# A change to a kernel

A Trainium2 kernel in Tile. Each change is traced through the code before it is run; then its result is given, and at the end why.

## The inputs

From the reference program:

~~~python
D_MODEL = 1024
BATCH = 1
SEQ = 512
DEPTH = 2
GRID_W = 64
CTX_LEN = 256
N_MIXERS = 4
GROUP_WIDTH = D_MODEL // N_MIXERS
HEAD_DIM = 64
A_HEADS = GROUP_WIDTH // HEAD_DIM
A_KV_HEADS = A_HEADS // 2
WINDOW = 128
BLK = 128
B_HEADS = GROUP_WIDTH // HEAD_DIM
B_QK_DIM = HEAD_DIM // 2
C_HEADS = GROUP_WIDTH // HEAD_DIM
RET_CHUNK = 128
D_HEADS = GROUP_WIDTH // HEAD_DIM
NA_ROWS = 8
NA_COLS = 16
NA_QCB = 16
NA_KCB = 2 * NA_QCB
D_FF = 4 * D_MODEL
ROPE_BASE = 10000.0
EPS = 1e-6
NEG_INF = -1e30
IN_WIDTHS = (A_HEADS * HEAD_DIM, A_KV_HEADS * HEAD_DIM, A_KV_HEADS * HEAD_DIM,
             2 * B_HEADS * B_QK_DIM, 2 * B_HEADS * B_QK_DIM, B_HEADS * HEAD_DIM,
             C_HEADS * HEAD_DIM, C_HEADS * HEAD_DIM, C_HEADS * HEAD_DIM, C_HEADS * HEAD_DIM,
             D_HEADS * HEAD_DIM, D_HEADS * HEAD_DIM, D_HEADS * HEAD_DIM)
IN_WIDTH = sum(IN_WIDTHS)
kernel_name = 'hybrid_parallel_heads_dit_block'
~~~

The reference program's inputs, by name, type and shape:

~~~text
x: float32 [1, 512, 1024]
c: float32 [1, 1024]
ctx: float32 [1, 256, 1024]
c_ctx: float32 [1024]
w_mod: float32 [2, 1024, 6144]
b_mod: float32 [2, 6144]
norm1_g: float32 [2, 1024]
norm2_g: float32 [2, 1024]
w_in: float32 [2, 1024, 3072]
w_out: float32 [2, 1024, 1024]
a_qnorm_g: float32 [2, 64]
a_knorm_g: float32 [2, 64]
a_sink: float32 [2, 4]
b_qnorm_g: float32 [2, 32]
b_knorm_g: float32 [2, 32]
b_lambda_q1: float32 [2, 32]
b_lambda_k1: float32 [2, 32]
b_lambda_q2: float32 [2, 32]
b_lambda_k2: float32 [2, 32]
b_subln_g: float32 [2, 64]
c_decay_fwd: float32 [2, 4]
c_decay_bwd: float32 [2, 4]
c_gn_g: float32 [2, 64]
d_qnorm_g: float32 [2, 64]
d_knorm_g: float32 [2, 64]
d_rpb: float32 [2, 4, 15, 31]
w_mlp1: float32 [2, 1024, 4096]
w_mlp2: float32 [2, 4096, 1024]
~~~

## The kernel

This version passes the check below. Parts that the changes do not touch are left out, as marked.

~~~python
import math
from contextlib import ExitStack
import numpy as np
import concourse.bass as bass
import concourse.tile as tile
from concourse import mybir
from concourse._compat import with_exitstack
F32 = mybir.dt.float32
F32R = mybir.dt.float32r
AF = mybir.ActivationFunctionType
OP = mybir.AluOpType
PSUM = bass.MemoryType.PSUM
D = 1024
NX = 512
NC_ = 256
NT = NX + NC_
DEPTH = 2
DFF = 4096
EPS = 1e-6
NEG = -1e30
KC = 8
SRC_COLS = {'a_q': 0, 'a_k': 256, 'a_v': 384, 'b_q': 512, 'b_k': 768, 'b_v': 1024,
            'c_q': 1280, 'c_k': 1536, 'c_v': 1792, 'c_g': 2048, 'd_q': 2304, 'd_k': 2560, 'd_v': 2816}
def in_tiles():
    t = []
    def add(name, base, cols):
        t.append((name, [SRC_COLS[base] + c for c in cols]))
    r64 = list(range(64))
# ... lines 29 to 32 left out
    for g, parts in (('b', 'qkv'), ('c', 'qkvg'), ('d', 'qkv')):
# ... lines 34 to 37 left out
TILES = in_tiles()
TIDX = {n: i for i, (n, _) in enumerate(TILES)}
COLS = ['n1'] * 8 + ['n2'] * 8 + ['bm'] * 48 + ['aq', 'aqp', 'ak', 'akp', 'bq', 'bqp', 'bk', 'bkp', 'bs', 'cg', 'dq', 'dk']
CB = {'n1': 0, 'n2': 8, 'bm': 16}
for _i, _n in enumerate(COLS[64:]):
    CB[_n] = 64 + _i
NCOL = len(COLS)
LEAD = 0.25
MMB = 3
PTB = 2
PSB = 2
ZQ = 4
U3 = 22
MID = 9
PB = 4
PTS = 4
WR = 3
WB = 4
BOOST = 100
def weave(units, ins, ats, cost_in, cost_at, tail, lead, boost):
    n = len(units)
    ready = {}
    def fill_stream():
        for i, (x, u) in enumerate(units):
            g = ins[x](u)
            done = 0
            try:
                while True:
                    done += next(g)
                    yield i + min(done / cost_in[x], 0.99)
            except StopIteration as e:
                ready[i] = e.value
            yield i + 1.0
        if tail is not None:
            done = 0
            for c in tail:
                done += c
                yield n + done / 30e3
        while True:
            yield 1e9
    fs = fill_stream()
    pos = 0.0
    for i, (x, u) in enumerate(units):
        while i not in ready:
            pos = next(fs)
        done = 0
        g = ats[x](u, *ready[i])
        while True:
            with boost():
                c = next(g, None)
            if c is None:
                break
            done += c
            goal = i + 1 + min(done / cost_at[x], 1.0) + lead
            while pos < goal:
                pos = next(fs)
    if tail is not None:
        for _ in tail:
            pass
@with_exitstack
def body(ctx: ExitStack, tc, A):
    nc = tc.nc
    V, S, G, T, SY = nc.vector, nc.scalar, nc.gpsimd, nc.tensor, nc.sync
    cons = ctx.enter_context(tc.tile_pool(name="cons", bufs=1))
    main = ctx.enter_context(tc.tile_pool(name="main", bufs=1))
    wp = ctx.enter_context(tc.tile_pool(name="wp", bufs=2))
    pp = ctx.enter_context(tc.tile_pool(name="pp", bufs=1, space=PSUM))
    dr = ctx.enter_context(tc.tile_pool(name="dr", bufs=1, space=bass.MemoryType.DRAM))
    cnt = [0]
    def nm(p):
        cnt[0] += 1
        return f"{p}{cnt[0]}"
    def psmm():
        return pp.tile([128, 512], F32, name=nm("mm"), tag="mm", bufs=MMB)
    def pst():
        return pp.tile([128, 512], F32, name=nm("pt"), tag="pt", bufs=PTB)
    def pso():
        return pp.tile([128, 512], F32, name=nm("po"), tag="po", bufs=1)
    def pss():
        return pp.tile([128, 512], F32, name=nm("ps"), tag="ps", bufs=PSB)
    S.preload_act_table_set("natural_log_exp_and_others")
    ident = cons.tile([128, 128], F32, name="ident")
    SY.dma_start(out=ident, in_=A['ident'])
    gcols = {}
    for G, w in ((1, D), (2, 64), (4, 32)):
        t = cons.tile([128, G], F32, name=f"gcol{G}")
# ... lines 124 to 127 left out
    zcol = cons.tile([128, 1], F32, name="zcol")
    V.memset(zcol, 0.0)
    epsc = cons.tile([128, 1], F32, name="epsc")
    V.memset(epsc, EPS)
    colc = cons.tile([128, 2, NCOL], F32, name="colc")
    SY.dma_start(out=colc, in_=A['cols'])
    cc = cons.tile([128, 2, 8], F32, name="cc")
    SY.dma_start(out=cc, in_=A['cc'])
    rowb = cons.tile([128, 2, 12 + 128], F32, name="rowb")
    SY.dma_start(out=rowb, in_=A['rowb'])
    ce = cons.tile([128, 2, 8], F32, name="ce")
    S.activation(ce, cc, AF.Exp, scale=-1.0)
    V.tensor_scalar(ce, ce, 1.0, None, op0=OP.add)
    V.reciprocal(ce, ce)
    sil = cons.tile([128, 8, 2], F32, name="sil")
    V.tensor_tensor(sil.rearrange("p k v -> p v k"), ce, cc, op=OP.mult)
    sel2 = cons.tile([128, 2, 2], F32, name="sel2")
# ... lines 145 to 147 left out
    def rstd(ps, sq, n, G):
        J = n // 128
        st = ps[0][0][:, 0:J * G]
        for j in range(J):
            T.matmul(st[:, G * j:G * j + G], lhsT=sq[:, 128 * j:128 * j + 128], rhs=gcols[G], start=True, stop=True)
        e3 = cons.tile([128, 32], F32, name=nm("e3"), tag="rs", bufs=4)[:, 0:J * G]
        e4 = cons.tile([128, 32], F32, name=nm("e4"), tag="rs", bufs=4)[:, 0:J * G]
        S.activation(e3, st, AF.Ln, bias=epsc)
        S.activation(e3, e3, AF.Exp, scale=-0.5)
        V.scalar_tensor_tensor(e4, st, EPS, e3, op0=OP.add, op1=OP.mult)
        V.tensor_tensor(e4, e4, e3, op=OP.mult)
        V.scalar_tensor_tensor(e4, e4, -3.0, e3, op0=OP.add, op1=OP.mult)
        S.activation(sq[:, 0:n].rearrange("p (c r) -> p c r", r=128 // G), e4.unsqueeze(2).to_broadcast([128, J * G, 128 // G]), AF.Copy)
        for ap, s, l in ps:
            for j in range(l // 128):
                T.transpose(ap[:, 128 * j:128 * j + 128], sq[:, s + 128 * j:s + 128 * j + 128], ident)
    def split(src, hi, lo):
        S.activation(hi, src, AF.Copy)
        V.tensor_tensor(lo, src, hi.bitcast(F32), op=OP.subtract)
    def wload(src):
        res = []
        for c in range(0, 1024, 512):
            r = wp.tile([128, 512], F32, name=nm("wr"), tag="wr", bufs=WR)
            SY.dma_start(out=r, in_=src[:, c:c + 512])
            hi = wp.tile([128, 512], F32R, name=nm("wh"), tag="wh", bufs=WB)
            lo = wp.tile([128, 512], F32R, name=nm("wl"), tag="wl", bufs=WB)
            split(r, hi, lo)
            res.append((hi.rearrange("p (k m) -> p k m", m=128), lo.rearrange("p (k m) -> p k m", m=128)))
        return res
    xd = None
    def halves(n):
        r = [(0, 512)]
        if n > 512:
            r.append((512, n - 512))
        return r
    def drain(g):
        try:
            while True:
                next(g)
        except StopIteration as e:
            return e.value
    def gemm(w, act, n):
        outs = [(psmm()[:, :l], s, l) for s, l in halves(n)]
        for p, s, l in outs:
            for hf, (whi, wlo) in enumerate(w):
                for k in range(4):
                    ah, al = act[4 * hf + k]
                    T.matmul(p, lhsT=whi[:, k], rhs=ah[:, s:s + l], start=(hf + k == 0), stop=False)
                    T.matmul(p, lhsT=whi[:, k], rhs=al[:, s:s + l], start=False, stop=False)
                    T.matmul(p, lhsT=wlo[:, k], rhs=ah[:, s:s + l], start=False, stop=(4 * hf + k == 7))
                    if k % 2 == 1:
                        yield 6 * l * 0.43
        return outs
    def u3(p):
        return main.tile([128, 768], F32, name=nm(p), tag="u3", bufs=U3)
    def u3r(p):
        return main.tile([128, 768], F32R, name=nm(p), tag="u3", bufs=U3)
    def zq(pool):
        return pool.tile([128, 768], F32, name=nm("zq"), tag="zq", bufs=ZQ)
    def zm(pool):
        return pool.tile([128, 768], F32, name=nm("zm"), tag="zm", bufs=2)
    def mod_cols(L, modc, row, c0, n):
        p2 = pst()
        for j in range(n):
            T.transpose(p2[:, 2 * j:2 * j + 2], row[:, 128 * j:128 * j + 128], ident[0:2, 0:2])
        V.tensor_tensor(modc[:, c0:c0 + n, :], p2[:, 0:2 * n].rearrange("p (j v) -> p j v", v=2),
                        colc[:, L, 16 + c0:16 + c0 + n].unsqueeze(2).to_broadcast([128, n, 2]), op=OP.add)
    def mods_first(modc):
        for nb in range(8):
            p = psmm()
            for a, l in ((0, 768), (768, 768), (1536, 512)):
                r = main.tile([128, 768], F32, name=nm("w0"), tag="h", bufs=16)
                SY.dma_start(out=r[:, :l], in_=A['wmod0'][nb, :, a:a + l])
                for j in range(l // 256):
                    k = a // 256 + j
                    T.matmul(p[0:2, 0:256], lhsT=sil[:, k, :], rhs=r[:, 256 * j:256 * j + 256], start=(k == 0), stop=(k == 7))
            row = wp.tile([2, 512], F32, name=nm("mrow"), tag="wr", bufs=WR)
            S.activation(row[:, 0:256], p[0:2, 0:256], AF.Copy)
            mod_cols(0, modc, row, 2 * nb, 2)
    def mods_pe(L, modc, blocks):
        for nb in blocks:
            p = psmm()
            for k in range(8):
                r = wp.tile([128, 512], F32, name=nm("wr"), tag="wr", bufs=WR)
                SY.dma_start(out=r, in_=A['wmod'][L, nb, k // 2][:, 512 * (k % 2):512 * (k % 2) + 512])
                T.matmul(p[0:2, :], lhsT=sil[:, k, :], rhs=r, start=(k == 0), stop=(k == 7))
                yield 858
            row = wp.tile([2, 512], F32, name=nm("mrow"), tag="wr", bufs=WR)
            S.activation(row, p[0:2, :], AF.Copy)
            mod_cols(L, modc, row, 4 * nb, 4)
            yield 500
    def mods_dve(L, modc, blocks, pool):
        for nb in blocks:
            acc = pool.tile([128, 2, 512], F32, name=nm("acc"), tag="acc", bufs=2)
            for kk in range(4):
                r = pool.tile([128, 1024], F32, name=nm("wm"), tag="wm", bufs=2)
                SY.dma_start(out=r, in_=A['wmod'][L, nb, kk])
                r2 = r.rearrange("p (k m) -> p k m", m=512)
                for j in range(2):
                    k = 2 * kk + j
                    for v in range(2):
                        if k == 0:
                            V.tensor_scalar(acc[:, v], r2[:, j], sil[:, k, v:v + 1], None, op0=OP.mult)
                        else:
                            V.scalar_tensor_tensor(acc[:, v], r2[:, j], sil[:, k, v:v + 1], acc[:, v], op0=OP.mult, op1=OP.add)
                if kk < 3:
                    yield 0
            p = pst()
            for v in range(2):
                T.matmul(p[0:2, :], lhsT=sel2[:, v, :], rhs=acc[:, v], start=(v == 0), stop=(v == 1))
            row = wp.tile([2, 512], F32, name=nm("mrow"), tag="wr", bufs=WR)
            S.activation(row, p[0:2, :], AF.Copy)
            mod_cols(L, modc, row, 4 * nb, 4)
            yield 0
    def sqacc(pool, acc, xk, n, first):
        if first:
            S.activation(acc[:, :n], xk, AF.Square)
        else:
            sq = zq(pool)
            S.activation(sq[:, :n], xk, AF.Square)
            V.tensor_tensor(acc[:, :n], acc[:, :n], sq[:, :n], op=OP.add)
    def nacc():
        return u3("nacc")
    def norm(pool, acc, xt, n, gcol, modc, base):
        ps = [(pss()[:, :l], s, l) for s, l in halves(n)]
        rstd(ps, acc, n, 1)
        y = zm(pool)
        for p, s, l in ps:
            S.activation(y[:, s:s + l], p, AF.Copy)
        gs = cons.tile([128, 8, 2], F32, name=nm("gs"), tag="gs", bufs=2)
        V.tensor_scalar(gs, modc[:, base + 8:base + 16, :], 1.0, -0.5, op0=OP.add, op1=OP.mult)
        V.tensor_tensor(gs, gs, gcol.unsqueeze(2).to_broadcast([128, 8, 2]), op=OP.mult)
        h = []
        for k in range(KC):
            u = zq(pool)
            V.tensor_tensor(u[:, :n], xt(k)[:, :n], y[:, :n], op=OP.mult)
            for v, (s, l) in enumerate(halves(n)):
                V.tensor_scalar(u[:, s:s + l], u[:, s:s + l], gs[:, k, v:v + 1], modc[:, base + k, v:v + 1],
                                op0=OP.mult, op1=OP.add)
            hh = main.tile([128, 768], F32R, name=nm("hh"), tag="h", bufs=16)
            hl = main.tile([128, 768], F32R, name=nm("hl"), tag="h", bufs=16)
            split(u[:, :n], hh[:, :n], hl[:, :n])
            h.append((hh, hl))
        return h
    prev_x = None
    modcs = [cons.tile([128, 48, 2], F32, name=f"modc{L}") for L in range(DEPTH)]
    for L in range(DEPTH):
        last = L == DEPTH - 1
        nq = NX if last else NT
        lam_init = 0.8 - 0.6 * math.exp(-0.3 * L)
        cl = colc[:, L, :]
        rb = rowb[:, L, :]
        modc = modcs[L]
        att = ExitStack()
        ap_ = att.enter_context(tc.tile_pool(name=f"att{L}", bufs=1))
        if prev_x is None:
            xts = []
            for c in range(8):
                t = u3("x")
                SY.dma_start(out=t, in_=A['xT'][:, c, :])
                xts.append(t)
            xsrc = A['xT']
            mods_first(modc)
        else:
            xts = prev_x
            xsrc = xd
        if prev_x is None:
            acc1 = nacc()
            for k in range(KC):
                sqacc(ap_, acc1, xts[k], NT, k == 0)
        h = norm(ap_, acc1, lambda k: xts[k], NT, cl[:, 0:8], modc, 0)
        def col(n):
            return cl[:, CB[n]:CB[n] + 1]
        gsc = cons.tile([128, 12], F32, name=nm("gsc"), tag="gsc", bufs=2)
        GI = {}
# ... lines 323 to 327 left out
        lt = cons.tile([128, 64], F32, name=nm("lt"), tag="lt", bufs=2)
        ls = cons.tile([128, 3], F32, name=nm("ls"), tag="ls", bufs=2)
# ... lines 330 to 334 left out
        nlam = cons.tile([128, 1], F32, name=nm("nlam"), tag="nlam", bufs=2)
        V.tensor_scalar(nlam, ls[:, 2:3], -1.0, None, op0=OP.mult)
        lg = cons.tile([128, 8], F32, name=nm("lg"), tag="lg", bufs=2)
        lsg_emit(nc, cons, nm, rb[:, 4:12], lg)
        nlg = cons.tile([128, 8], F32, name=nm("nlg"), tag="nlg", bufs=2)
        V.tensor_scalar(nlg, lg, -1.0, None, op0=OP.mult)
        of = [None] * 8
        def oft(c):
            of[c] = u3("of")
            return of[c]
        def inproj(name, n):
            return (yield from gemm(wload(A['win'][L, TIDX[name]]), h, n))
        def perm(ap):
            return ap[:, 0:512].rearrange("p (b r c) -> p r b c", b=4, r=8, c=16)
        def nat(ap):
            return ap.rearrange("p (r b c) -> p r b c", b=4, r=8, c=16)
        def hltile(nn):
            return u3r(nn)
        def ropetab(kind, gc, gp):
            t = ap_.tile([128, 2, 512], F32, name=nm("rt"), tag="grp", bufs=3)
            SY.dma_start(out=t, in_=A['rope' + kind])
            V.tensor_scalar(t[:, 0], t[:, 0], gc, None, op0=OP.mult)
            V.tensor_scalar(t[:, 1], t[:, 1], gp, None, op0=OP.mult)
            return t
        def qk(name, n, G, tab=None, gc=None, mask=None, permute=False):
            ps = yield from inproj(name, n)
            sq, t = zq(ap_), zq(ap_)
            for p, s, l in ps:
                if permute and s == 0:
                    S.activation(perm(sq), nat(p), AF.Square)
                else:
                    S.activation(sq[:, s:s + l], p, AF.Square)
            for p, s, l in ps:
                if tab is not None and s == 0:
                    sh = zq(ap_)
                    V.stream_shuffle(sh[:, 0:512], p, mask)
                    V.tensor_tensor(t[:, 0:512], p, tab[:, 0], op=OP.mult)
                    V.tensor_tensor(sh[:, 0:512], sh[:, 0:512], tab[:, 1], op=OP.mult)
                    V.tensor_tensor(t[:, 0:512], t[:, 0:512], sh[:, 0:512], op=OP.add)
                elif permute and s == 0:
                    S.activation(perm(t), nat(p), AF.Copy, scale=gc)
                else:
                    S.activation(t[:, s:s + l], p, AF.Copy, scale=gc)
            yield 0
            rstd(ps, sq, n, G)
            yield n * 1.7
            for p, s, l in ps:
                V.tensor_tensor(t[:, s:s + l], t[:, s:s + l], p, op=OP.mult)
            hi, lo = hltile("qh"), hltile("ql")
            split(t[:, :n], hi[:, :n], lo[:, :n])
            yield 0
            return hi, lo
        def vt(name, permute=False):
            ps = yield from inproj(name, NT)
            raw = zq(ap_)
            for p, s, l in ps:
                if permute and s == 0:
                    S.activation(perm(raw), nat(p), AF.Copy)
                else:
                    S.activation(raw[:, s:s + l], p, AF.Copy)
            vv = ap_.tile([128, 2, 6, 128], F32R, name=nm("vv"), tag="v", bufs=2)
            for s, l in halves(NT):
                p = pst()
                j0, nj = s // 128, l // 128
                for j in range(nj):
                    T.transpose(p[:, 128 * j:128 * j + 128], raw[:, s + 128 * j:s + 128 * j + 128], ident)
                pv = p[:, :l].rearrange("p (j h c) -> p h j c", h=2, c=64)
                split(pv, vv[:, :, j0:j0 + nj, 0:64], vv[:, :, j0:j0 + nj, 64:128])
                yield l
            return vv
        def mm3(out, lh, ll, rh, rl, start, stop):
            T.matmul(out, lhsT=lh, rhs=rh, start=start, stop=False)
            T.matmul(out, lhsT=lh, rhs=rl, start=False, stop=False)
            T.matmul(out, lhsT=ll, rhs=rh, start=False, stop=stop)
        def pvmm(po, c0, l, vv, hh, t, ph, pl, start, stop):
            if stop:
                T.matmul(po[0:64, c0:c0 + l], lhsT=vv[:, hh, t, 0:64], rhs=pl, start=False, stop=False)
            T.matmul(po[:, c0:c0 + l], lhsT=vv[:, hh, t], rhs=ph, start=start, stop=stop)
            if not stop:
                T.matmul(po[0:64, c0:c0 + l], lhsT=vv[:, hh, t, 0:64], rhs=pl, start=False, stop=False)
        def evac_t(po, l):
            ev = ap_.tile([64, 512], F32, name=nm("ev"), tag="PT", bufs=PTS)
            S.activation(ev[:, :l], po[64:128, :l], AF.Copy)
            return ev
        def ptile():
            return ap_.tile([128, 768], F32, name=nm("P"), tag="P", bufs=PB)
        def smalls():
            return cons.tile([128, 16], F32, name=nm("sm"), tag="sm", bufs=8)
        def ptt():
            return (ap_.tile([128, 512], F32R, name=nm("pth"), tag="PT", bufs=PTS),
                    ap_.tile([128, 512], F32R, name=nm("ptl"), tag="PT", bufs=PTS))
        def rowmax(dst, src, init, acc):
            V.tensor_tensor_reduce(dst, src, zcol.to_broadcast([128, src.shape[-1]]), 1.0, init, OP.add, OP.max, acc)
        def band_pair(items, sinks):
# ... lines 429 to 435 left out
            for i, (n, q, k, mask) in enumerate(items):
                win = [] if n >= 4 else [t for t in (n - 1, n, n + 1) if 0 <= t < 4]
                w = 128 * len(win)
                P = ptile()
# ... lines 440 to 465 left out
        def grptile():
            return ap_.tile([128, 1024], F32, name=nm("gp"), tag="grp", bufs=3)
        def in_a(_):
            tabq, tabk = ropetab('A', GI['aq'], GI['aqp']), ropetab('A', GI['ak'], GI['akp'])
            k = yield from qk('ak', NT, 2, tabk, GI['ak'], m16)
            v = yield from vt('av')
            q = []
            for r in range(2):
                q.append((yield from qk(f'aq{r}', nq, 2, tabq, GI['aq'], m16)))
            return q, k, v
# ... lines 476 to 509 left out
        def headnorm(raw, n):
            sq = zm(ap_)
            S.activation(sq[:, :n], raw[:, :n], AF.Square)
            ps = [(pss()[:, :l], s, l) for s, l in halves(n)]
            rstd(ps, sq, n, 2)
            return ps
        def in_b(u):
            if u == 0:
                tabs['b'] = ropetab('B', GI['bq'], GI['bqp']), ropetab('B', GI['bk'], GI['bkp'])
            tabq, tabk = tabs['b']
            k = yield from qk(f'bk{u}', NT, 4, tabk, GI['bk'], m8)
            v = yield from vt(f'bv{u}')
            q = yield from qk(f'bq{u}', nq, 4, tabq, GI['bq'], m8)
            return q, k, v
        def at_b(u, q, k, v):
            vv = v
            raw = oft(2 + u)
            for hh in range(2):
# ... lines 528 to 537 left out
                for n2 in range(nblk // 2):
# ... lines 539 to 541 left out
                    for n in (2 * n2, 2 * n2 + 1):
# ... lines 543 to 548 left out
                        for j in range(2):
                            P = ptile()
# ... lines 551 to 585 left out
        def cqk(name, n, sc):
            ps = yield from inproj(name, n)
            t = zq(ap_)
            for p, s, l in ps:
                S.activation(t[:, s:s + l], p, AF.Copy, scale=sc)
            hi, lo = hltile("cqh"), hltile("cql")
            split(t[:, :n], hi[:, :n], lo[:, :n])
            return hi, lo
        def in_c(u):
            k = yield from cqk(f'ck{u}', NT, 1.0)
            v = yield from vt(f'cv{u}')
            q = yield from cqk(f'cq{u}', nq, 0.125)
            ps = yield from inproj(f'cg{u}', nq)
            gt, ge = u3("gt"), zq(ap_)
            for p, s, l in ps:
# ... lines 601 to 607 left out
        def at_c(u, q, k, v, gt):
            vv = v
            raw = oft(4 + u)
            for hh in range(2):
# ... lines 612 to 615 left out
                tx = ap_.tile([128, 2, 512], F32, name=nm("tx"), tag="grp", bufs=3)
                SY.dma_start(out=tb[:, 0:896], in_=A['dd'][:, 0:896])
                SY.dma_start(out=tx.rearrange("p t i -> p (t i)"), in_=A['dd'][:, 896:1920])
                tn = zm(ap_)
# ... lines 620 to 626 left out
                for t in range(2):
                    tw = zm(ap_)
# ... lines 629 to 633 left out
                for part in range(1 if last else 2):
# ... lines 635 to 638 left out
                    for i, t in enumerate(kts):
# ... lines 640 to 647 left out
                        P = ptile()
# ... lines 649 to 658 left out
        def in_d(u):
            k = yield from qk(f'dk{u}', NT, 2, None, GI['dk'], None, True)
            v = yield from vt(f'dv{u}', True)
            q = yield from qk(f'dq{u}', nq, 2, None, GI['dq'], None, True)
            return q, k, v
# ... lines 664 to 714 left out
        units = [('a', 0), ('b', 0), ('b', 1), ('c', 0), ('c', 1), ('d', 0), ('d', 1)]
        ins = {'a': in_a, 'b': in_b, 'c': in_c, 'd': in_d}
        ats = {'a': at_a, 'b': at_b, 'c': at_c, 'd': at_d}
        per = (7800 if not last else 5200)
        cost_in = {'a': 4.2 * per, 'b': 3.2 * per, 'c': 4.1 * per, 'd': 3.2 * per}
        cost_at = {x: (c if not last else c * .82) for x, c in {'a': 38e3, 'b': 21e3, 'c': 19e3, 'd': 21e3}.items()}
        weave(units, ins, ats, cost_in, cost_at, mods_pe(0, modc, range(4, 12)) if L == 0 else None, LEAD, lambda: tc.high_priority(offset=BOOST))
        att.close()
        mlp = ExitStack()
        mp = mlp.enter_context(tc.tile_pool(name=f"mlp{L}", bufs=1))
        osp = []
        for c in range(8):
            hi = main.tile([128, 768], F32R, name=nm("oh"), tag="h", bufs=16)
            lo = main.tile([128, 768], F32R, name=nm("ol"), tag="h", bufs=16)
            split(of[c][:, :nq], hi[:, :nq], lo[:, :nq])
            osp.append((hi, lo))
        xts = [None] * 8
        acc2 = nacc()
        for m in range(8):
            xr = u3("xr")
            SY.dma_start(out=xr[:, :nq], in_=xsrc[:, m, :nq])
            ps = drain(gemm(wload(A['wout'][L, m]), osp, nq))
            xts[m] = u3("x")
            for v, (p, s, l) in enumerate(ps):
                V.scalar_tensor_tensor(xts[m][:, s:s + l], p, modc[:, 16 + m, v:v + 1], xr[:, s:s + l],
                                       op0=OP.mult, op1=OP.add)
            sqacc(mp, acc2, xts[m][:, :nq], nq, m == 0)
        h2 = norm(mp, acc2, lambda k: xts[k], nq, cl[:, 8:16], modc, 24)
        if not last:
            xd = dr.tile([128, 8, 768], F32, name="xd")
        md = mods_dve(L + 1, modcs[L + 1], range(12), mp) if not last else iter(())
        for Q in range(4):
            mid = []
            for f in range(8):
                ps = drain(gemm(wload(A['w1'][L, 8 * Q + f]), h2, nq))
                next(md, None)
                r = zq(mp)
# ... lines 752 to 754 left out
                hi = u3r("mh")
                lo = mp.tile([128, 768], F32R, name=nm("ml"), tag="mid", bufs=MID)
# ... lines 757 to 759 left out
            for m in range(8):
                ps = drain(gemm(wload(A['w2'][L, Q, m]), mid, nq))
                next(md, None)
                for v, (p, s, l) in enumerate(ps):
                    xx = xts[m][:, s:s + l]
                    V.scalar_tensor_tensor(xx, p, modc[:, 40 + m, v:v + 1], xx, op0=OP.mult, op1=OP.add)
                if Q == 3:
                    if not last:
                        if m == 0:
                            acc1 = nacc()
                        sqacc(mp, acc1, xts[m][:, :], NT, m == 0)
                    if last:
                        SY.dma_start(out=A['out'][:, m, :], in_=xts[m][:, 0:512])
                    else:
                        SY.dma_start(out=xd[:, m, :], in_=xts[m][:, :])
        prev_x = xts
        for _ in md:
            pass
        mlp.close()
def lsg_emit(nc, pool, nm, src, dst):
    V, S = nc.vector, nc.scalar
    n = src.shape[-1]
    def t(p):
        return pool.tile([128, n], F32, name=nm(p), tag="lsg", bufs=8)
    e, s, q, r = t("le"), t("ls"), t("lq"), t("lr")
    V.tensor_scalar(s, src, -1.0, None, op0=OP.mult)
    V.tensor_tensor(s, s, src, op=OP.min)
    S.activation(e, s, AF.Exp)
    V.tensor_scalar(s, e, 2.0, None, op0=OP.add)
    V.reciprocal(s, s)
    V.tensor_tensor(s, s, e, op=OP.mult)
    V.tensor_tensor(q, s, s, op=OP.mult)
    terms = 9
    V.memset(r, 2.0 / (2 * terms + 1))
    for i in range(terms - 1, -1, -1):
        V.tensor_tensor(r, r, q, op=OP.mult)
        V.tensor_scalar(r, r, 2.0 / (2 * i + 1), None, op0=OP.add)
    V.tensor_tensor(r, r, s, op=OP.mult)
    V.tensor_scalar(s, src, 0.0, None, op0=OP.min)
    V.tensor_tensor(dst, s, r, op=OP.subtract)
def _consts():
# ... lines 801 to 804 left out
    def rope(dh, reps):
# ... lines 806 to 816 left out
        return np.ascontiguousarray(np.stack([np.tile(cos, (reps, 1)), np.tile(sin, (reps, 1))], 1))
# ... lines 818 to 829 left out
def _dbias_index():
    bad = 15 * 31
    qr, qc = np.arange(128) // 16, np.arange(128) % 16
    def blk(n, t):
        kr, kc = np.arange(128) // 16, np.arange(128) % 16 + 16 * t
        qcol = qc + 16 * n
        cs = np.clip(qcol - 8, 0, 48)
        dr = kr[None, :] - qr[:, None] + 7
        dc = np.clip(kc[None, :] - qcol[:, None] + 15, 0, 30)
        ok = (kc[None, :] >= cs[:, None]) & (kc[None, :] < cs[:, None] + 16)
        return np.where(ok, dr * 31 + dc, bad)
    return np.concatenate([blk(0, 0), blk(0, 1), blk(1, 0), blk(1, 1), blk(1, 2), blk(3, 2), blk(3, 3)], 1)
def _pack(inp):
# ... lines 843 to 859 left out
    w1 = g['w_mlp1'].reshape(DEPTH, 8, 128, 32, 128).transpose(0, 3, 2, 1, 4)
    a['w1'] = np.ascontiguousarray(w1).reshape(DEPTH, 32, 128, 1024)
    w2 = g['w_mlp2'].reshape(DEPTH, 4, 8, 128, 8, 128).transpose(0, 1, 4, 3, 2, 5)
    a['w2'] = np.ascontiguousarray(w2).reshape(DEPTH, 4, 8, 128, 1024)
    wm = g['w_mod'].reshape(DEPTH, 4, 2, 128, 12, 512).transpose(0, 4, 1, 3, 2, 5)
    a['wmod'] = np.ascontiguousarray(wm).reshape(DEPTH, 12, 4, 128, 1024)
    w0 = g['w_mod'][0, :, :2048].reshape(8, 128, 8, 256).transpose(2, 1, 0, 3)
    a['wmod0'] = np.ascontiguousarray(w0).reshape(8, 128, 2048)
    cols = np.zeros((128, DEPTH, NCOL), f)
    def part(n):
        half = n // 4
        i = np.arange(n)
        return (i // (2 * half)) * 2 * half + (i % (2 * half) + half) % (2 * half)
    for l in range(DEPTH):
# ... lines 874 to 876 left out
        for n, src, d in (('aq', 'a_qnorm_g', 64), ('ak', 'a_knorm_g', 64), ('bq', 'b_qnorm_g', 32), ('bk', 'b_knorm_g', 32)):
            v = g[src][l]
            cols[:, l, CB[n]] = np.tile(v, 128 // d)
            cols[:, l, CB[n + 'p']] = np.tile(v[part(d)], 128 // d)
        for n, src in (('bs', 'b_subln_g'), ('cg', 'c_gn_g'), ('dq', 'd_qnorm_g'), ('dk', 'd_knorm_g')):
            cols[:, l, CB[n]] = np.tile(g[src][l], 2)
    a['cols'] = cols
    row = np.concatenate([g['a_sink'], g['c_decay_fwd'], g['c_decay_bwd'], g['b_lambda_q1'], g['b_lambda_k1'],
                          g['b_lambda_q2'], g['b_lambda_k2']], 1)
# ... lines 886 to 891 left out
def kernel(**inputs):
# ... lines 893 to 895 left out
    arrays, A = {}, {}
    for n, a in _pack(inputs).items():
        a = np.ascontiguousarray(a)
        arrays[f"in_{n}_dram"] = a
        A[n] = nc.dram_tensor(f"in_{n}_dram", a.shape, mybir.dt.from_np(a.dtype), kind="ExternalInput").ap()
    A['out'] = nc.dram_tensor("out_0_dram", (128, 8, NX), F32, kind="ExternalOutput").ap()
# ... lines 902 to 907 left out
~~~

## The check

Each version is built for the chip and then run in the instruction-level simulator with its race detector on. The run must end, and the outputs must be finite and agree with the reference within bounds. A version can fail by a data race, a semaphore race, a deadlock, NaN or inf, wrong values, a read of memory that it has not written, or a refusal by the build. The simulator fills memory that was never written with NaN and refuses most reads of bytes that still belong to an earlier tile. Tile gives a tile its slot at its first write; tiles of one tag take their slots in the order in which the code first writes them, while other ready work may be reordered; a deadlock over slots is found when the kernel is built. The race detector takes semaphore waits and drains, with what follows from them, as order. Queue order serves between TensorE's matmuls and transposes, except in the row-tile case below; on another engine it does not order a compute instruction's write after an earlier compute instruction's read, whatever the distance. It also counts as data races, when nothing orders them, two engines on one PSUM bank and 32-partition quadrant, reads included; two matmuls from different row tiles of one tiling mode into one bank and quadrant; and two Pool instructions in which different Q7 cores both read or both write the same 16 partitions, the cores being counted from each operand's start partition. A wait on an engine's compute instruction covers its earlier compute instructions. Most reads of SBUF or PSUM bytes last written under another tensor's name are refused, padding included.

## Change 1, to the kernel above

~~~diff
--- before.py
+++ after.py
@@ -42,18 +42,21 @@
 for _i, _n in enumerate(COLS[64:]):
     CB[_n] = 64 + _i
 NCOL = len(COLS)
-LEAD = 0.25
+LEAD = [0.25, 0.25]
 MMB = 3
 PTB = 2
 PSB = 2
 ZQ = 4
-U3 = 22
-MID = 9
-PB = 4
+U3 = 20
+MID = 14
+WPRI = 0
+PB = 6
 PTS = 4
 WR = 3
 WB = 4
-BOOST = 100
+BOOST = 0
+ORDER = ['a0 b0 b1 c0 c1 d0 d1'] * 2
+CAT = {'a': 38e3, 'b': 21e3, 'c': 19e3, 'd': 21e3}
 def weave(units, ins, ats, cost_in, cost_at, tail, lead, boost):
     n = len(units)
     ready = {}
@@ -171,7 +174,8 @@
             SY.dma_start(out=r, in_=src[:, c:c + 512])
             hi = wp.tile([128, 512], F32R, name=nm("wh"), tag="wh", bufs=WB)
             lo = wp.tile([128, 512], F32R, name=nm("wl"), tag="wl", bufs=WB)
-            split(r, hi, lo)
+            with tc.high_priority(offset=WPRI):
+                split(r, hi, lo)
             res.append((hi.rearrange("p (k m) -> p k m", m=128), lo.rearrange("p (k m) -> p k m", m=128)))
         return res
     xd = None
@@ -186,8 +190,8 @@
                 next(g)
         except StopIteration as e:
             return e.value
-    def gemm(w, act, n):
-        outs = [(psmm()[:, :l], s, l) for s, l in halves(n)]
+    def gemm(w, act, parts):
+        outs = [(psmm()[:, :l], s, l) for s, l in parts]
         for p, s, l in outs:
             for hf, (whi, wlo) in enumerate(w):
                 for k in range(4):
@@ -202,28 +206,29 @@
         return main.tile([128, 768], F32, name=nm(p), tag="u3", bufs=U3)
     def u3r(p):
         return main.tile([128, 768], F32R, name=nm(p), tag="u3", bufs=U3)
-    def zq(pool):
-        return pool.tile([128, 768], F32, name=nm("zq"), tag="zq", bufs=ZQ)
-    def zm(pool):
-        return pool.tile([128, 768], F32, name=nm("zm"), tag="zm", bufs=2)
-    def mod_cols(L, modc, row, c0, n):
+    def zq():
+        return main.tile([128, 768], F32, name=nm("zq"), tag="zq", bufs=ZQ)
+    def zm():
+        return main.tile([128, 768], F32, name=nm("zm"), tag="zm", bufs=2)
+    def mod_cols(L, modc, row, cs, n):
         p2 = pst()
         for j in range(n):
             T.transpose(p2[:, 2 * j:2 * j + 2], row[:, 128 * j:128 * j + 128], ident[0:2, 0:2])
-        V.tensor_tensor(modc[:, c0:c0 + n, :], p2[:, 0:2 * n].rearrange("p (j v) -> p j v", v=2),
-                        colc[:, L, 16 + c0:16 + c0 + n].unsqueeze(2).to_broadcast([128, n, 2]), op=OP.add)
+        V.tensor_tensor(modc[:, cs, :], p2[:, 0:2 * n].rearrange("p (j v) -> p j v", v=2),
+                        colc[:, L, 16:64][:, cs].unsqueeze(2).to_broadcast([128, n, 2]), op=OP.add)
     def mods_first(modc):
         for nb in range(8):
             p = psmm()
             for a, l in ((0, 768), (768, 768), (1536, 512)):
-                r = main.tile([128, 768], F32, name=nm("w0"), tag="h", bufs=16)
+                r = u3("w0")
                 SY.dma_start(out=r[:, :l], in_=A['wmod0'][nb, :, a:a + l])
                 for j in range(l // 256):
                     k = a // 256 + j
                     T.matmul(p[0:2, 0:256], lhsT=sil[:, k, :], rhs=r[:, 256 * j:256 * j + 256], start=(k == 0), stop=(k == 7))
-            row = wp.tile([2, 512], F32, name=nm("mrow"), tag="wr", bufs=WR)
+            row = zm()[0:2, 0:512]
             S.activation(row[:, 0:256], p[0:2, 0:256], AF.Copy)
-            mod_cols(0, modc, row, 2 * nb, 2)
+            mod_cols(0, modc, row, slice(nb, nb + 9, 8), 2)
+            yield nb
     def mods_pe(L, modc, blocks):
         for nb in blocks:
             p = psmm()
@@ -232,64 +237,69 @@
                 SY.dma_start(out=r, in_=A['wmod'][L, nb, k // 2][:, 512 * (k % 2):512 * (k % 2) + 512])
                 T.matmul(p[0:2, :], lhsT=sil[:, k, :], rhs=r, start=(k == 0), stop=(k == 7))
                 yield 858
-            row = wp.tile([2, 512], F32, name=nm("mrow"), tag="wr", bufs=WR)
+            row = zm()[0:2, 0:512]
             S.activation(row, p[0:2, :], AF.Copy)
-            mod_cols(L, modc, row, 4 * nb, 4)
+            mod_cols(L, modc, row, slice(4 * nb, 4 * nb + 4), 4)
             yield 500
     def mods_dve(L, modc, blocks, pool):
         for nb in blocks:
-            acc = pool.tile([128, 2, 512], F32, name=nm("acc"), tag="acc", bufs=2)
+            acc = pool.tile([128, 2, 512], F32, name=nm("acc"), tag="acc", bufs=1)
             for kk in range(4):
-                r = pool.tile([128, 1024], F32, name=nm("wm"), tag="wm", bufs=2)
-                SY.dma_start(out=r, in_=A['wmod'][L, nb, kk])
-                r2 = r.rearrange("p (k m) -> p k m", m=512)
                 for j in range(2):
+                    r = pool.tile([128, 512], F32, name=nm("wm"), tag="wm", bufs=2)
+                    SY.dma_start(out=r, in_=A['wmod'][L, nb, kk, :, 512 * j:512 * j + 512])
                     k = 2 * kk + j
                     for v in range(2):
                         if k == 0:
-                            V.tensor_scalar(acc[:, v], r2[:, j], sil[:, k, v:v + 1], None, op0=OP.mult)
+                            V.tensor_scalar(acc[:, v], r, sil[:, k, v:v + 1], None, op0=OP.mult)
                         else:
-                            V.scalar_tensor_tensor(acc[:, v], r2[:, j], sil[:, k, v:v + 1], acc[:, v], op0=OP.mult, op1=OP.add)
+                            V.scalar_tensor_tensor(acc[:, v], r, sil[:, k, v:v + 1], acc[:, v], op0=OP.mult, op1=OP.add)
                 if kk < 3:
                     yield 0
             p = pst()
             for v in range(2):
                 T.matmul(p[0:2, :], lhsT=sel2[:, v, :], rhs=acc[:, v], start=(v == 0), stop=(v == 1))
-            row = wp.tile([2, 512], F32, name=nm("mrow"), tag="wr", bufs=WR)
+            row = zm()[0:2, 0:512]
             S.activation(row, p[0:2, :], AF.Copy)
-            mod_cols(L, modc, row, 4 * nb, 4)
+            mod_cols(L, modc, row, slice(4 * nb, 4 * nb + 4), 4)
             yield 0
-    def sqacc(pool, acc, xk, n, first):
+    def sqacc(acc, x, s, l, first):
+        c = slice(s, s + l)
         if first:
-            S.activation(acc[:, :n], xk, AF.Square)
+            S.activation(acc[:, c], x[:, c], AF.Square)
         else:
-            sq = zq(pool)
-            S.activation(sq[:, :n], xk, AF.Square)
-            V.tensor_tensor(acc[:, :n], acc[:, :n], sq[:, :n], op=OP.add)
+            sq = zq()
+            S.activation(sq[:, :l], x[:, c], AF.Square)
+            V.tensor_tensor(acc[:, c], acc[:, c], sq[:, :l], op=OP.add)
     def nacc():
         return u3("nacc")
-    def norm(pool, acc, xt, n, gcol, modc, base):
-        ps = [(pss()[:, :l], s, l) for s, l in halves(n)]
-        rstd(ps, acc, n, 1)
-        y = zm(pool)
-        for p, s, l in ps:
-            S.activation(y[:, s:s + l], p, AF.Copy)
-        gs = cons.tile([128, 8, 2], F32, name=nm("gs"), tag="gs", bufs=2)
-        V.tensor_scalar(gs, modc[:, base + 8:base + 16, :], 1.0, -0.5, op0=OP.add, op1=OP.mult)
-        V.tensor_tensor(gs, gs, gcol.unsqueeze(2).to_broadcast([128, 8, 2]), op=OP.mult)
-        h = []
+    def gains(gs, modc, base, gcol, k, n):
+        V.tensor_scalar(gs[:, k:k + n], modc[:, base + 8 + k:base + 8 + k + n, :], 1.0, -0.5, op0=OP.add, op1=OP.mult)
+        V.tensor_tensor(gs[:, k:k + n], gs[:, k:k + n], gcol[:, k:k + n].unsqueeze(2).to_broadcast([128, n, 2]), op=OP.mult)
+    def norm_stat(acc, s, l):
+        p = pss()[:, :l]
+        rstd([(p, 0, l)], acc[:, s:s + l], l, 1)
+        return p
+    def norm_chunk(h, k, x, y, gs, modc, base, s, l, v):
+        c = slice(s, s + l)
+        sh = modc[:, base + k, v:v + 1]
+        u = zq()
+        V.scalar_tensor_tensor(u[:, :l], x[:, c], gs[:, k, v:v + 1], y, op0=OP.mult, op1=OP.mult)
+        S.activation(h[k][0][:, c], u[:, :l], AF.Identity, bias=sh)
+        V.scalar_tensor_tensor(h[k][1][:, c], u[:, :l], sh, h[k][0][:, c].bitcast(F32), op0=OP.add, op1=OP.subtract)
+    def norm_group(h, xts, acc, gs, modc, base, s, l, v):
+        y = norm_stat(acc, s, l)
+        yield
         for k in range(KC):
-            u = zq(pool)
-            V.tensor_tensor(u[:, :n], xt(k)[:, :n], y[:, :n], op=OP.mult)
-            for v, (s, l) in enumerate(halves(n)):
-                V.tensor_scalar(u[:, s:s + l], u[:, s:s + l], gs[:, k, v:v + 1], modc[:, base + k, v:v + 1],
-                                op0=OP.mult, op1=OP.add)
-            hh = main.tile([128, 768], F32R, name=nm("hh"), tag="h", bufs=16)
-            hl = main.tile([128, 768], F32R, name=nm("hl"), tag="h", bufs=16)
-            split(u[:, :n], hh[:, :n], hl[:, :n])
-            h.append((hh, hl))
-        return h
-    prev_x = None
+            norm_chunk(h, k, xts[k], y, gs, modc, base, s, l, v)
+            yield
+    def htiles():
+        return [(main.tile([128, 768], F32R, name=nm("hh"), tag="h", bufs=16),
+                 main.tile([128, 768], F32R, name=nm("hl"), tag="h", bufs=16)) for _ in range(KC)]
+    def gstile():
+        return cons.tile([128, 8, 2], F32, name=nm("gs"), tag="gs", bufs=2)
+    LATCTX = [(0, 512, 0), (512, 256, 1)]
+    LATHALF = [(0, 256, 0), (256, 256, 0)]
     modcs = [cons.tile([128, 48, 2], F32, name=f"modc{L}") for L in range(DEPTH)]
     for L in range(DEPTH):
         last = L == DEPTH - 1
@@ -300,22 +310,26 @@
         modc = modcs[L]
         att = ExitStack()
         ap_ = att.enter_context(tc.tile_pool(name=f"att{L}", bufs=1))
-        if prev_x is None:
+        if L == 0:
             xts = []
             for c in range(8):
                 t = u3("x")
                 SY.dma_start(out=t, in_=A['xT'][:, c, :])
                 xts.append(t)
             xsrc = A['xT']
-            mods_first(modc)
-        else:
-            xts = prev_x
-            xsrc = xd
-        if prev_x is None:
             acc1 = nacc()
             for k in range(KC):
-                sqacc(ap_, acc1, xts[k], NT, k == 0)
-        h = norm(ap_, acc1, lambda k: xts[k], NT, cl[:, 0:8], modc, 0)
+                sqacc(acc1, xts[k], 0, NT, k == 0)
+            ys = [norm_stat(acc1, s, l) for s, l, _ in LATCTX]
+            h = htiles()
+            gs = gstile()
+            for k in mods_first(modc):
+                gains(gs, modc, 0, cl[:, 0:8], k, 1)
+                for y, (s, l, v) in zip(ys, LATCTX):
+                    norm_chunk(h, k, xts[k], y, gs, modc, 0, s, l, v)
+        else:
+            xsrc = xd
+            h = hnext
         def col(n):
             return cl[:, CB[n]:CB[n] + 1]
         gsc = cons.tile([128, 12], F32, name=nm("gsc"), tag="gsc", bufs=2)
@@ -343,7 +357,7 @@
             of[c] = u3("of")
             return of[c]
         def inproj(name, n):
-            return (yield from gemm(wload(A['win'][L, TIDX[name]]), h, n))
+            return (yield from gemm(wload(A['win'][L, TIDX[name]]), h, halves(n)))
         def perm(ap):
             return ap[:, 0:512].rearrange("p (b r c) -> p r b c", b=4, r=8, c=16)
         def nat(ap):
@@ -358,7 +372,7 @@
             return t
         def qk(name, n, G, tab=None, gc=None, mask=None, permute=False):
             ps = yield from inproj(name, n)
-            sq, t = zq(ap_), zq(ap_)
+            sq, t = zq(), zq()
             for p, s, l in ps:
                 if permute and s == 0:
                     S.activation(perm(sq), nat(p), AF.Square)
@@ -366,7 +380,7 @@
                     S.activation(sq[:, s:s + l], p, AF.Square)
             for p, s, l in ps:
                 if tab is not None and s == 0:
-                    sh = zq(ap_)
+                    sh = zq()
                     V.stream_shuffle(sh[:, 0:512], p, mask)
                     V.tensor_tensor(t[:, 0:512], p, tab[:, 0], op=OP.mult)
                     V.tensor_tensor(sh[:, 0:512], sh[:, 0:512], tab[:, 1], op=OP.mult)
@@ -386,7 +400,7 @@
             return hi, lo
         def vt(name, permute=False):
             ps = yield from inproj(name, NT)
-            raw = zq(ap_)
+            raw = zq()
             for p, s, l in ps:
                 if permute and s == 0:
                     S.activation(perm(raw), nat(p), AF.Copy)
@@ -508,7 +522,7 @@
                         V.tensor_tensor(o[r][64 * g:64 * g + 64, 128 * n:128 * n + 128], po[0:64, c:c + 128],
                                         ev[:, c:c + 128], op=OP.add)
         def headnorm(raw, n):
-            sq = zm(ap_)
+            sq = zm()
             S.activation(sq[:, :n], raw[:, :n], AF.Square)
             ps = [(pss()[:, :l], s, l) for s, l in halves(n)]
             rstd(ps, sq, n, 2)
@@ -585,7 +599,7 @@
                 V.scalar_tensor_tensor(raw[:, s:s + l], raw[:, s:s + l], GI['bs'], p, op0=OP.mult, op1=OP.mult)
         def cqk(name, n, sc):
             ps = yield from inproj(name, n)
-            t = zq(ap_)
+            t = zq()
             for p, s, l in ps:
                 S.activation(t[:, s:s + l], p, AF.Copy, scale=sc)
             hi, lo = hltile("cqh"), hltile("cql")
@@ -596,7 +610,7 @@
             v = yield from vt(f'cv{u}')
             q = yield from cqk(f'cq{u}', nq, 0.125)
             ps = yield from inproj(f'cg{u}', nq)
-            gt, ge = u3("gt"), zq(ap_)
+            gt, ge = u3("gt"), zq()
             for p, s, l in ps:
                 S.activation(ge[:, s:s + l], p, AF.Exp, scale=-1.0)
                 S.activation(gt[:, s:s + l], p, AF.Copy)
@@ -616,7 +630,7 @@
                 tx = ap_.tile([128, 2, 512], F32, name=nm("tx"), tag="grp", bufs=3)
                 SY.dma_start(out=tb[:, 0:896], in_=A['dd'][:, 0:896])
                 SY.dma_start(out=tx.rearrange("p t i -> p (t i)"), in_=A['dd'][:, 896:1920])
-                tn = zm(ap_)
+                tn = zm()
                 V.tensor_scalar(tn[:, 0:128], tb[:, 384:512], 0.0, lf, op0=OP.max, op1=OP.mult)
                 V.tensor_scalar(tb[:, 384:512], tb[:, 384:512], 0.0, nlb, op0=OP.min, op1=OP.mult)
                 V.tensor_tensor(tb[:, 384:512], tb[:, 384:512], tn[:, 0:128], op=OP.add)
@@ -625,7 +639,7 @@
                 S.activation(tb[:, 0:384], tb[:, 0:384], AF.Exp, scale=nlb)
                 S.activation(tb[:, 512:896], tb[:, 512:896], AF.Exp, scale=lf)
                 for t in range(2):
-                    tw = zm(ap_)
+                    tw = zm()
                     SY.dma_start(out=tw[:, 0:512], in_=A['dd'][:, 1920 + 512 * t:2432 + 512 * t])
                     S.activation(tw[:, 0:512], tw[:, 0:512], AF.Exp, scale=nlb)
                     S.activation(tx[:, t], tx[:, t], AF.Exp, scale=lf)
@@ -712,69 +726,96 @@
                         V.tensor_tensor(dst, src[0], src[1], op=OP.add)
                     else:
                         V.tensor_tensor(od[rows, 512:768], po[0:64, 0:256], ev[:, 0:256], op=OP.add)
-        units = [('a', 0), ('b', 0), ('b', 1), ('c', 0), ('c', 1), ('d', 0), ('d', 1)]
+        units = [(x[0], int(x[1])) for x in ORDER[L].split()]
         ins = {'a': in_a, 'b': in_b, 'c': in_c, 'd': in_d}
         ats = {'a': at_a, 'b': at_b, 'c': at_c, 'd': at_d}
         per = (7800 if not last else 5200)
         cost_in = {'a': 4.2 * per, 'b': 3.2 * per, 'c': 4.1 * per, 'd': 3.2 * per}
-        cost_at = {x: (c if not last else c * .82) for x, c in {'a': 38e3, 'b': 21e3, 'c': 19e3, 'd': 21e3}.items()}
-        weave(units, ins, ats, cost_in, cost_at, mods_pe(0, modc, range(4, 12)) if L == 0 else None, LEAD, lambda: tc.high_priority(offset=BOOST))
+        cost_at = {x: c * (.82 if last else 1) for x, c in CAT.items()}
+        weave(units, ins, ats, cost_in, cost_at, mods_pe(0, modc, range(4, 12)) if L == 0 else None, LEAD[L], lambda: tc.high_priority(offset=BOOST))
         att.close()
         mlp = ExitStack()
         mp = mlp.enter_context(tc.tile_pool(name=f"mlp{L}", bufs=1))
+        def midt(p):
+            return mp.tile([128, 768], F32R, name=nm(p), tag="mid", bufs=MID)
         osp = []
         for c in range(8):
-            hi = main.tile([128, 768], F32R, name=nm("oh"), tag="h", bufs=16)
-            lo = main.tile([128, 768], F32R, name=nm("ol"), tag="h", bufs=16)
+            hi, lo = (u3r("oh"), u3r("ol")) if c == 7 else (midt("oh"), midt("ol"))
             split(of[c][:, :nq], hi[:, :nq], lo[:, :nq])
             osp.append((hi, lo))
         xts = [None] * 8
         acc2 = nacc()
-        for m in range(8):
-            xr = u3("xr")
-            SY.dma_start(out=xr[:, :nq], in_=xsrc[:, m, :nq])
-            ps = drain(gemm(wload(A['wout'][L, m]), osp, nq))
-            xts[m] = u3("x")
-            for v, (p, s, l) in enumerate(ps):
-                V.scalar_tensor_tensor(xts[m][:, s:s + l], p, modc[:, 16 + m, v:v + 1], xr[:, s:s + l],
-                                       op0=OP.mult, op1=OP.add)
-            sqacc(mp, acc2, xts[m][:, :nq], nq, m == 0)
-        h2 = norm(mp, acc2, lambda k: xts[k], nq, cl[:, 8:16], modc, 24)
+        groups = LATHALF if last else LATCTX
+        h2 = None
+        gs2 = gstile()
+        gains(gs2, modc, 24, cl[:, 8:16], 0, 8)
+        pend = iter(())
+        for s, l, v in groups:
+            for m in range(8):
+                xr = u3("xr")
+                SY.dma_start(out=xr[:, :l], in_=xsrc[:, m, s:s + l])
+                ps = drain(gemm(wload(A['wout'][L, m]), osp, [(s, l)]))
+                if s == 0:
+                    xts[m] = u3("x")
+                V.scalar_tensor_tensor(xts[m][:, s:s + l], ps[0][0], modc[:, 16 + m, v:v + 1], xr[:, :l], op0=OP.mult, op1=OP.add)
+                sqacc(acc2, xts[m], s, l, m == 0)
+                next(pend, None)
+            for _ in pend:
+                pass
+            if h2 is None:
+                h2 = htiles()
+            pend = norm_group(h2, xts, acc2, gs2, modc, 24, s, l, v)
+        next(pend)
         if not last:
             xd = dr.tile([128, 8, 768], F32, name="xd")
         md = mods_dve(L + 1, modcs[L + 1], range(12), mp) if not last else iter(())
         for Q in range(4):
             mid = []
             for f in range(8):
-                ps = drain(gemm(wload(A['w1'][L, 8 * Q + f]), h2, nq))
+                g = gemm(wload(A['w1'][L, 8 * Q + f]), h2, halves(nq))
+                for _ in pend:
+                    pass
+                ps = drain(g)
                 next(md, None)
-                r = zq(mp)
+                r = zq()
                 for p, s, l in ps:
                     S.activation(r[:, s:s + l], p, AF.Relu)
                 S.activation(r[:, :nq], r[:, :nq], AF.Square)
-                hi = u3r("mh")
-                lo = mp.tile([128, 768], F32R, name=nm("ml"), tag="mid", bufs=MID)
+                hi, lo = (u3r("mh"), u3r("ml")) if f == 0 else (midt("mh"), midt("ml"))
                 V.tensor_copy(hi[:, :nq], r[:, :nq])
                 V.tensor_tensor(lo[:, :nq], r[:, :nq], hi[:, :nq].bitcast(F32), op=OP.subtract)
                 mid.append((hi, lo))
-            for m in range(8):
-                ps = drain(gemm(wload(A['w2'][L, Q, m]), mid, nq))
-                next(md, None)
-                for v, (p, s, l) in enumerate(ps):
-                    xx = xts[m][:, s:s + l]
-                    V.scalar_tensor_tensor(xx, p, modc[:, 40 + m, v:v + 1], xx, op0=OP.mult, op1=OP.add)
-                if Q == 3:
-                    if not last:
-                        if m == 0:
-                            acc1 = nacc()
-                        sqacc(mp, acc1, xts[m][:, :], NT, m == 0)
-                    if last:
-                        SY.dma_start(out=A['out'][:, m, :], in_=xts[m][:, 0:512])
-                    else:
-                        SY.dma_start(out=xd[:, m, :], in_=xts[m][:, :])
-        prev_x = xts
-        for _ in md:
-            pass
+            norm_next = Q == 3 and not last
+            for parts in [[(s, l)] for s, l, _ in LATCTX] if norm_next else [halves(nq)]:
+                for m in range(8):
+                    ps = drain(gemm(wload(A['w2'][L, Q, m]), mid, parts))
+                    next(md, None)
+                    next(pend, None)
+                    for p, s, l in ps:
+                        xx = xts[m][:, s:s + l]
+                        V.scalar_tensor_tensor(xx, p, modc[:, 40 + m, s // 512:s // 512 + 1], xx, op0=OP.mult, op1=OP.add)
+                    if Q == 3:
+                        s, l = parts[0]
+                        if last:
+                            SY.dma_start(out=A['out'][:, m, :], in_=xts[m][:, 0:512])
+                        else:
+                            if m == 0 and s == 0:
+                                acc1 = nacc()
+                            sqacc(acc1, xts[m], s, l, m == 0)
+                            SY.dma_start(out=xd[:, m, s:s + l], in_=xts[m][:, s:s + l])
+                if norm_next:
+                    s, l = parts[0]
+                    for _ in pend:
+                        pass
+                    if s == 0:
+                        for _ in md:
+                            pass
+                        hnext = htiles()
+                        gs1 = gstile()
+                        gains(gs1, modcs[1], 0, colc[:, 1, 0:8], 0, 8)
+                    pend = norm_group(hnext, xts, acc1, gs1, modcs[1], 0, s, l, s // 512)
+            for _ in pend:
+                pass
         mlp.close()
 def lsg_emit(nc, pool, nm, src, dst):
     V, S = nc.vector, nc.scalar
@@ -864,6 +905,7 @@
     wm = g['w_mod'].reshape(DEPTH, 4, 2, 128, 12, 512).transpose(0, 4, 1, 3, 2, 5)
     a['wmod'] = np.ascontiguousarray(wm).reshape(DEPTH, 12, 4, 128, 1024)
     w0 = g['w_mod'][0, :, :2048].reshape(8, 128, 8, 256).transpose(2, 1, 0, 3)
+    w0 = w0.reshape(2, 4, 128, 8, 2, 128).transpose(1, 4, 2, 3, 0, 5)
     a['wmod0'] = np.ascontiguousarray(w0).reshape(8, 128, 2048)
     cols = np.zeros((128, DEPTH, NCOL), f)
     def part(n):
~~~

### Trace

1. Inventory, in diff order.
- Constants: `LEAD` becomes a list, `U3` 22→20, `MID` 9→14, `PB` 4→6, `BOOST` 0, new `WPRI`, `ORDER`, `CAT`.
- `wload`: split under `high_priority(offset=0)`.
- `gemm`: takes a list of column parts.
- `zq`/`zm`: move to pool `main`.
- `mod_cols`: takes a slice. `mods_first`: becomes a generator, w0 in tag `u3`, row in `zm`. `mods_pe`/`mods_dve`: row in `zm`; acc one buffer, wm 512 wide.
- `sqacc`, `gains`, `norm_stat`, `norm_chunk`, `norm_group`, `htiles`, `gstile`: norm by column group, y read from PSUM tag `ps`.
- Layer start: L0 interleaves norm with mods; L1 uses `hnext`.
- Out projection: osp in `mid` and `u3`, two column groups. MLP: mid pair 0 in `u3`; Q=3 of L0 split by columns.
- `_pack`: wmod0 reordered.

2. Space, visible bytes per partition.
- Before, attention: u3 22·3072=67584, h 49152, wp 22528, zq 12288, zm 6144, grp 12288, v 12288, PT 8192, P 12288: 202752.
- After, attention: u3 61440, h 49152, zq 12288, zm 6144, wp 22528, grp 12288, v 12288, PT 8192, P 18432: 202752.
- After, MLP: 61440+49152+12288+6144+22528 plus mid 43008, acc 4096, wm 4096: also 202752.
- cons is unchanged; its visible tiles, rounded to 32 bytes, come to about 5.7 KB, so the total is near 208450 against about 212,800. The peak equals the old attention peak, which was built with the same cons tiles. PSUM stays 3+2+1+2=8 banks.

3. Does the wmod0 order match the strided `mod_cols`? Axes after `reshape(2,4,128,8,2,128)` are a,b,p,k,c,m, with global block 8a+2b+c. `transpose(1,4,2,3,0,5)` gives nb=2b+c and then per k the blocks a=0,1. So 256 columns of nb hold blocks nb and nb+8. `slice(nb, nb+9, 8)` gives 0,8 at nb=0; 3,11 at nb=3; 7,15 at nb=7. `colc[:, L, 16:64][:, cs]` picks the same biases. Values agree.

4. L0 norm. `norm_chunk` k reads `modc[:, k]` as shift and, through `gains`, `modc[:, 8+k]`; both are written by `mod_cols` before `yield nb` with nb=k. Remaining modc columns 16..47 come from `mods_pe` blocks 4..11, exhausted at the end of `weave`, before `gains(gs2, modc, 24...)`. No unwritten column is read.

5. Operand legality in `norm_chunk`. The first VectorE op has x in SBUF, y in PSUM, one pointer scalar: the Trainium skill allows at most one PSUM tensor input, and pointer scalars do not count. The ScalarE `Identity` with a bias is a cheap filler function present in every table set, so the preloaded set serves. The third op gives (u+sh)−hi, the same sum as ScalarE's scale-1 fma, so lo is the true residual. Factor −0.5 in `gains` still cancels the −2 of rstd's correction.

6. PSUM `ps` tag, two slots. L0 start: two `norm_stat` tiles are held to chunk 7; `mods_first` uses only mm and pt. Later: group 1's y is consumed before group 2's stat is asked for, since `for _ in pend` precedes `next(pend)`. In rstd, transposes overwrite st in the same bank, after Ln and the EPS op read it; Tile tracks same-bank pairs. No third tile is needed while two are held.

7. Could w0 in `u3` block? 8 x + acc1 = 9, leaving 11 slots for rotating w0 tiles, each freed by its matmuls, which precede the next tile in code. Progress holds.

8. u3 during attention with 20. `LEAD` is 0.25 as before: during unit i, unit i+1 is in and unit i+2 reaches about a quarter, 6240 of 24960 cost units, inside its first gemm (7925). At c0: of 5, c0 5, c1 5 = 15; at c1: of 6, c1 5, d0 4 = 15. Even another pair gives 17. At_a, at_b, at_c and at_d are partly unseen; the printed allocations fit.

9. `zm` two slots with rows added. The tail starts at pos 7; at c1 the goal tops out at 6.25, so no `mods_pe` row falls between `tn` and `tw` of at_c. In the MLP only `mods_dve` rows use it. Each row writes and reads partitions 0:2, columns 0:256 or 0:512, all written. zq: qk holds sq, t, sh = 3 of 4, and fill units are sequential; `pend` is drained before attention begins.

10. Out projection. osp: c=0..6 take 14 mid tiles = 14 slots; c=7 takes two u3. u3 then: of 8 + 2 = 10, later 2 + x 8 + acc2 + xr = 12. Trip s=0,m=0 makes xts[0] and writes columns 0:512; trip s=512,m=7 writes 512:768 with xr `[:, :256]`. Last layer: 0:256 and 256:512. acc2 columns are disjoint between rstd of group 1 and sqacc of group 2; m==0 writes each first.

11. Does the pend schedule lose a chunk? Group 2: m=0 runs the stat, m=1..7 run chunks 0..6, the drain runs chunk 7. Then `next(pend)` runs group 2's stat, and its eight chunks run before `drain(g)`. Is `gemm` started too early? It is a generator, so only `wload` runs at the call; matmuls are emitted after all h2 writes. h2 takes the 16 h slots only after the last inproj of h.

12. MLP mid. Pair 0 in u3, f=1..7 use 14 mid slots. The next Q's first write waits on w2 gemms that stand earlier. u3: 8+2+acc1. `md` yields 4·12=48 times; Q0..Q2 make 48 nexts, and the drain in Q=3, s=0 finishes the generator before `gains(gs1, modcs[1]...)`. The wm slice `[L, nb, kk, :, 512j:...]` is the same half as r2[:, j].

13. Q=3, L0. First pass updates 0:512 for all m, sums acc1, stores xd. hnext takes h slots whose h2 readers (w1) are already emitted. Second pass: next(pend) reads xts[k] columns 0:512 while 512:768 is updated; disjoint. modc index s//512 is 0, then 1. The final pend drain completes hnext 512:768 before L1. xd columns 0:512 are written before L1 reads them as 0:256 and 256:512, under the same tile.

14. Unseen bodies might call `zq` or `zm` with the old argument; the printed lines do not show it, and every printed call is converted. An offset of 0 for priority changes no dependency.

15. Weighing. No fault followed from any step. The riskiest new access is w1's gemm on h2 columns 512:768, which are normed after the generator is made; the `for _ in pend` before `drain(g)` closes it. Slot pressure in u3 at 20 is the next risk and counts below its limit. The forecast is that the version should pass.

Verdict before the run: it passes the check (chance of passing: 86 in 100).

### Result

The version passed the check.

## Why change 1 passed

A near version was refused by the build:

~~~text
ValueError: Not enough space for pool "mlp0" with 50 kb per partition, max_allocated=0 in MemoryType.SB. There was 48.28125 kb per partition left
  Pool allocated at kernel.py:728
  line 926, in kernel: body(tc, A)
~~~

From that version to this one (the hunks that bear on the fault; 12 others are left out):

~~~diff
--- before.py
+++ after.py
@@ -43,16 +43,19 @@
     CB[_n] = 64 + _i
 NCOL = len(COLS)
-LEAD = 0.25
+LEAD = [0.25, 0.25]
 MMB = 3
 PTB = 2
 PSB = 2
 ZQ = 4
-U3 = 22
+U3 = 20
 MID = 14
-PB = 4
+WPRI = 0
+PB = 6
 PTS = 4
 WR = 3
 WB = 4
-BOOST = 100
+BOOST = 0
+ORDER = ['a0 b0 b1 c0 c1 d0 d1'] * 2
+CAT = {'a': 38e3, 'b': 21e3, 'c': 19e3, 'd': 21e3}
 def weave(units, ins, ats, cost_in, cost_at, tail, lead, boost):
     n = len(units)
~~~

The version holds because shared space was returned before the pools grew. Space was the tightest place. The line that keeps it right is `U3 = 20`.

The near version has `U3 = 22` with `MID = 14`. Its "mlp0" pool needs mid 14·3072 = 43008, acc 4096 and wm 2·2048 = 4096 bytes. That is 51200 bytes, the 50 kb of the message, against 48.28125 kb left.

Two u3 slots fewer return 6144 bytes, 6 kb, from pool `main`. That leaves 54.28125 kb, so 4.28125 kb is spare. The attention pool also comes to 50 kb by its printed tags with `PB = 6`: v 12288, grp 12288, PT 8192, P 18432. At `U3 = 22` it would not fit either (not run). With the near version's `PB = 4` it needs 44 kb, which explains why the refusal names "mlp0". The rule, that a pool must fit in what the open pools leave, comes from the message.

The smaller u3 still suffices in the printed code: 15 slots at the c units of attention, 12 in the output projection and 11 in the MLP. The order of the late norm is kept by `for _ in pend:` before `ps = drain(g)`, because `gemm` emits no matmul until it is advanced.

On a chip. No chip run of this version is shown, and a pass in the simulator leaves that open.

The trace in hindsight. The forecast was right. Step 2 decided it: 202752 bytes in both phases, plus visible cons tiles. A recount of those tiles gives 5696 bytes and a total of 208448, which "near 208450" matches. The message, read against a limit of about 208 KiB, implies about 5,800 bytes outside the counted tags; the spare stays above 4 kb.

Recounts of steps 3, 8, 10, 11, 12 and 13 agree: blocks 3 and 11, cost 7925, 15 and 17 slots, 12 slots, 48 yields. Two details are false, without effect on the verdict. Step 8 gives 6240 of 24960 for every unit i+2, but a c unit in layer 0 has 4.1·7800 = 31980, whose quarter, 7995, lies past its first gemm (7925). So a pair of c tiles can be taken already while b runs: at b1, of 4, b1 4, its `qs` and `ks` 4, c0 5 and c1 2 make 19, still below 20. In step 12 it is not the drain that finishes `md`: the 48 nexts of Q0..Q2 reach its last yield, the first `next(md, None)` of Q=3 ends it, and the drain finds nothing left.

Step 8 left at_a, at_b, at_c and at_d partly open, and step 14 left hidden `zq`/`zm` calls open; the pass settles both for the build and simulator.

To carry over. When a change moves tags into a long-lived pool and deepens tags of a scoped pool, add up the bytes separately for each scoped pool that opens beside it, here attention and MLP. Then check that the tag cut to pay for it still covers its largest number of live tiles.
